# A change to a kernel

A Trainium2 kernel in raw Bass. Each change is traced through the code before it is run; then its result is given, and at the end why.

## The inputs

From the reference program:

~~~python
D_MODEL = 1024
BATCH = 1
SEQ = 512
DEPTH = 2
N_A = max(1, DEPTH // 2)
N_B = DEPTH - N_A
HGRN_HEADS = 8
HGRN_DK = D_MODEL // HGRN_HEADS
HGRN_DV = D_MODEL // HGRN_HEADS
HGRN_FDIM = HGRN_HEADS * HGRN_DK
HGRN_CHUNK = 16
SB_HEADS = 8
SB_HEAD_DIM = 128
SB_DIM = SB_HEADS * SB_HEAD_DIM
SB_QBLOCK = 128
PEER_HEADS = 4
PEER_NKEYS = 128
PEER_N = PEER_NKEYS * PEER_NKEYS
PEER_DK = 256
PEER_TOPK = 16
PEER_TOKEN_BLOCK = 128
NORM_EPS = 1e-6
DEPTH_2 = 1
CONV_CH = 512
CONV_WIDTH = 31
N_HEADS = 8
N_KV_HEADS = 2
HEAD_DIM = 64
WINDOW = 128
ATTN_BLOCK = 128
N_GROUPS = 4
EXPERTS_PER_GROUP = 8
N_EXPERTS = N_GROUPS * EXPERTS_PER_GROUP
EXPERT_TOP_K = 2
D_FF_EXPERT = 512
MOE_BLOCK = 128
Q_DIM = N_HEADS * HEAD_DIM
KV_DIM = N_KV_HEADS * HEAD_DIM
IN_COLS = 2 * CONV_CH + Q_DIM + 2 * KV_DIM + 2 * D_MODEL
_drawn_inputs = setup_inputs
def setup_inputs(seed=0):
    out = dict(first_inputs(seed))
    for name, value in second_inputs(seed + 1).items():
        if name != "x":
            out[name + "_2"] = value
    return out
def setup_inputs(seed=0):
    import zlib
    import numpy as np
    out = dict(_drawn_inputs(seed))
    spreads = {}
    factors = {'norm_mix_g': 3.157,
     'norm_ffn_g': 3.292,
     'hgrn_onorm_g': 2.845,
     'kv_ada_b': 3.149,
     'kv_norm_g': 3.787,
     'ln_conv_g_2': 2.969,
     'ln_conv_b_2': 3.198,
     'sinks_2': 3.951,
     'b_expert_2': 9.667,
     'b_group_2': 3.629}
    for name, (base, spread) in spreads.items():
        noise = np.random.default_rng([zlib.crc32(name.encode()), seed]).standard_normal(out[name].shape)
        drawn = base * np.exp(spread * noise) if base else spread * noise
        out[name] = __import__('jax').numpy.asarray(drawn.astype(out[name].dtype))
    for name, factor in factors.items():
        out[name] = (out[name] * factor).astype(out[name].dtype)
    return out
~~~

## The kernel

This version passes the check below. Parts that the changes do not touch are left out, as marked.

~~~python
import concourse.bass as bass
from concourse import mybir
from contextlib import ExitStack
F32 = mybir.dt.float32
I32 = mybir.dt.int32
U32 = mybir.dt.uint32
ALU = mybir.AluOpType
ACT = mybir.ActivationFunctionType
AXIS_X = mybir.AxisListType.X
P = 128
D = 1024
SEQ = 512
TT = SEQ // P
KD = D // P
# ... lines 15 to 24 left out
def build_program(nc, A, out):
    ctx = ExitStack()
    with ctx:
        sems = {}
        def sem(name):
            if name not in sems:
                sems[name] = ctx.enter_context(nc.semaphore(name))
            return sems[name]
# ... lines 33 to 42 left out
        arena = ctx.enter_context(nc.sbuf_tensor("arena", [P, WORDS], F32))
        psum = ctx.enter_context(nc.psum_tensor("psum", [P, 8, 512], F32))
        def mem(name, off, *dims, parts=(0, P), dt=None):
            pat, step = [], 1
            for d in reversed(dims):
                if isinstance(d, tuple):
                    pat.append([d[0], d[1]])
                    step = d[0] * d[1]
                else:
                    pat.append([step, d])
                    step *= d
            ap = bass.AP(arena, parts[0] * WORDS + layout[name] + off, [[WORDS, parts[1]]] + pat[::-1])
            return ap if dt is None else ap.bitcast(dt)
        def bank(b, off=0, *dims, parts=(0, P)):
            pat, step = [], 1
            for d in reversed(dims or (512,)):
                if isinstance(d, tuple):
                    pat.append([d[0], d[1]])
                    step = d[0] * d[1]
                else:
                    pat.append([step, d])
                    step *= d
            return bass.AP(psum, parts[0] * 4096 + b * 512 + off, [[4096, parts[1]]] + pat[::-1])
        ident = mem("ident", 0, P)
        ones = mem("ones", 0, P)
# ... lines 68 to 71 left out
        COL_SS, COL_RMS, COL_RSTD = 56, 60, 64
# ... lines 73 to 84 left out
        for hf in range(2):
# ... lines 86 to 94 left out
        for hf in range(2):
# ... lines 96 to 101 left out
        for hf in range(2):
# ... lines 103 to 139 left out
        def slot_free(sp, i):
# ... lines 141 to 146 left out
            else:
                hf = i >= marks["hgrn_in1"]
                sp.wait_ge(sem("a_pe"), a_pe(hf, A_LAST_USE[hf][i - marks[f"hgrn_in{int(hf)}"]]))
# ... lines 150 to 153 left out
        def w_arrived(pe, i):
# ... lines 155 to 167 stand in the diff
                chained[who] += 1
                ins.then_inc(sem(f"chain_{who}"), 1)
                eng.wait_ge(sem(f"chain_{who}"), chained[who])
            return link
# ... lines 172 to 175 left out
        H = lambda t, n0=0, n=D: mem("h", t * D + n0, n)
        MOD0 = dict(g1=("moda", 0), sh2=("moda", 1), sc2=("moda", 3), g2=("moda", 5))
        MOD1 = dict(g1=("moda", 0), sh2=("moda", 1), sc2=("moda", 3), g2=("t", 2))
        MODC = lambda n, k=0, w=1: mem("tiny", dict(shkv=0, sckv=8, sh1=16, sc1=24, sh1_0=64, sc1_0=72)[n] + k, w)
# ... lines 180 to 190 left out
        def setup_pool(pool):
# ... lines 192 to 194 left out
                               pattern=[[-1, P]], channel_multiplier=1).then_inc(sem("ident"), 1)
# ... lines 196 to 205 left out
            pool.wait_ge(sem("ident"), 1)
# ... lines 207 to 219 left out
                link(pool.tensor_copy(mem("cols", 72, 32, parts=(32 * q, 32)), mem("ident", 32 * q, 32, parts=(32 * q, 32))))
# ... lines 221 to 238 left out
        def setup_act(act):
            for at, n, row in ((0, 16, A["kv_ada_b"]), (16, 16, A["ada_b"][1, 0:2 * D]),
                               (32, 8, A["kv_norm_g"]), (40, 8, A["norm_mix_g"][1]), (96, 8, A["hgrn_onorm_g"][0])):
                act.dma_start(STAGED(at, n), row.rearrange("(k p) -> k p", p=P)).then_inc(sem("staged"), 16)
            x_half(act, 0)
            act.dma_start(KEYS_RAW, KEYS0).then_inc(sem("keys_in"), 16)
            act.dma_start(mem("r1", 0, 2 * D, parts=(0, 1)), A["norm_ffn_g"].rearrange("(a l) n -> a (l n)", a=1))\
                .then_inc(sem("gains_in"), 16)
            act.wait_ge(sem("columns"), 1)
            act.activation(mem("tiny", 104, KD), mem("tiny", 48, KD), ACT.Silu).then_inc(sem("c_silu"), 1)
            act.wait_ge(sem("lb"), 1)
            act.activation(mem("cols", COL_LB, 8), mem("cols", COL_L0, 8), ACT.Sigmoid).then_inc(sem("lb"), 1)
            act.wait_ge(sem("consts"), 1)
        def setup_dve(dve):
            dve.wait_ge(sem("turned_columns"), 1)
            dve.tensor_copy(mem("tiny", 0, 104), bank(0, 0, 104)).then_inc(sem("columns"), 1)
            dve.wait_ge(sem("columns"), 1)
            dve.tensor_tensor(mem("cols", COL_L0, 8), mem("tiny", 56, 8), mem("tiny", 88, 8), ALU.subtract)\
               .then_inc(sem("lb"), 1)
            dve.wait_ge(sem("c_silu"), 1)
            dve.tensor_copy(mem("tiny", 128, KD, 32), mem("tiny", 104, (1, KD), (0, 32))).then_inc(sem("c_silu"), 1)
            dve.wait_ge(sem("lb"), 2)
            dve.tensor_scalar(mem("cols", COL_OMLB, 8), mem("cols", COL_LB, 8), -1.0, 1.0, ALU.mult, ALU.add)
            dve.wait_ge(sem("consts"), 1)
        def setup_pe(pe):
            pe.wait_ge(sem("ident"), 1)
            pe.wait_ge(sem("staged"), 160)
            pe.transpose(bank(0, 0, 104), STAGED(0, 104), mem("ident", 0, 104, parts=(0, 104))).then_inc(sem("turned_columns"), 1)
            pe.wait_ge(sem("c_silu"), 2)
            pe.wait_ge(sem("consts"), 1)
        def last_norm_act(act):
            for t in range(TT):
                act.wait_ge(sem("combined"), 2 * (t + 1))
                act.activation(mem("t", 2 * D, D), H(t), ACT.Square,
                               accum_out=mem("cols", COL_SS + t, 1)).then_inc(sem("norm_sq"), 1)
                act.wait_ge(sem("norm_sq"), t + 1)
                act.activation(mem("cols", COL_RMS + t, 1), mem("cols", COL_SS + t, 1), ACT.Sqrt, scale=1.0 / D,
                               bias=col(COL_EPS)).then_inc(sem("norm_rms"), 1)
# ... lines 277 to 372 left out
                link(dve.tensor_tensor(oh[0], small(o_sel, (1, NSEL), (0, PK)), mem("iota", 0, (0, NSEL), (1, PK)), ALU.is_equal))
# ... lines 374 to 425 left out
            dve.tensor_copy(bank(XB0, 0, D), mem("r0", t % TT * D, D)).then_inc(sem("x_copied"), 1)
# ... lines 427 to 472 left out
                              mem("cols", 72, (0, GR), (0, GR), (1, 32)), ALU.mult).then_inc(sem("spread"), 1)
# ... lines 474 to 494 left out
        four = lambda name: [f"{name}{i}" for i in range(4)]
# ... lines 496 to 558 left out
        def mod_acc_dve(dve, j, link):
# ... lines 560 to 567 left out
            for k in range(1, KD):
                ins = dve.scalar_tensor_tensor(MOD_ACC(j), MOD_W(j)[:, k, :], C_COL(k), MOD_ACC(j), ALU.mult, ALU.add)
# ... lines 570 to 594 left out
        def mod_out_dve(dve, j, link):
# ... lines 596 to 600 left out
            if j in ROW_NO:
                dve.wait_ge(sem(f"mod_bias{j % 4}"), 16 * sum(i <= j and i % 4 == j % 4 for i in ROW_NO))
                ins = dve.scalar_tensor_tensor(MOD_ROW(j), bank(4 + j % 2, 0, 512, parts=(0, 1)), float(is_scale), MOD_ROW(j),
# ... lines 604 to 820 left out
            def out(i, c, b):
                w_arrived(pe, marks["hgrn_out0"] + c)
                did(matmuls(pe, bank(b), lambda k: head("X", k, i * P, P), lambda k: wslot(marks["hgrn_out0"] + c)[:, k, :], KD))
# ... lines 824 to 1156 left out
            def added(i, c, b):
                on_pe(f"o{i + 2 * c}")
                link(dve.tensor_tensor(bank(b), bank(b), mod(MOD0["g1"], 512 * c, 512), ALU.mult))
                return dve.tensor_tensor(H(i, 512 * c, 512), H(i, 512 * c, 512), bank(b), ALU.add)
# ... lines 1161 to 1163 left out
                link(dve.scalar_tensor_tensor(XN(i), H(i), mem("cols", COL_RSTD + i, 1), mod(MOD0["sc2"]), ALU.mult, ALU.mult))
# ... lines 1165 to 1259 left out
                link(dve.scalar_tensor_tensor(XN(t), H(t), mem("cols", COL_RSTD + t, 1), mod(rows["sc2"]), ALU.mult, ALU.mult))
# ... lines 1261 to 1348 left out
        def block_act(act, hf):
# ... lines 1350 to 1370 left out
            for k in range(KD):
                if k % 2 == 0:
                    on_pe(f"turn{k // 2}")
                did(act.activation(XA(hf, k), bank(k // 2, (k % 2) * 256, 256), ACT.Identity,
                                   scale=MODC("sckv", k), bias=MODC("shkv", k)))
# ... lines 1376 to 1434 left out
        CW, CC = 31, 4
        PADW = CW - 1 + SEQ
# ... lines 1437 to 1442 left out
        C_SMALL = CC * PADW + 10 * P
        CCOL = lambda c, r, n=1: mem("r6", C_SMALL + c * CROWS + r, n)
# ... lines 1445 to 1450 stand in the diff
        X6 = lambda hf, k, o=0, n=256: mem("r1", hf * 2 * D + k * 256 + o, n)
# ... lines 1452 to 1456 left out
        GA = lambda m, o=0, n=256: mem("r5", 2 * D + m * 256 + o, n)
# ... lines 1458 to 1464 stand in the diff
# ... lines 1465 to 1472 left out
        C_PE = [(four("turn") + ["g0", "g1", "a0", "a1", "q0", "q1", "kk", "vv"] + heads
# ... lines 1474 to 1480 stand in the diff
                 for norms, heads, last in (
                     (["sq5_0", "rms5_0", "sq5_1", "rms5_1", "sq6_0", "rms6_0", "sq6_1", "rms6_1"], apart(ACT_HEADS),
# ... lines 1483 to 1495 stand in the diff
# ... lines 1496 to 1505 left out
        def second_pe(pe, hf):
            on_act = lambda name: pe.wait_ge(sem("c_act"), c_act(hf, name))
            on_dve = lambda name: pe.wait_ge(sem("c_dve"), c_dve(hf, name))
            did = lambda ins: ins.then_inc(sem("c_pe"), 1)
            def turned_both(src):
                for b in range(4):
                    for k in (2 * b, 2 * b + 1):
                        for i in range(2):
                            last = pe.transpose(bank(b, (k % 2) * 256 + i * P, P), src(2 * hf + i, k), ident)
                    did(last)
# ... lines 1516 to 1656 left out
            if hf:
                def out(i, c):
# ... lines 1659 to 1679 stand in the diff
# ... lines 1680 to 1682 left out
# ... lines 1683 to 1690 stand in the diff
                did(matmuls(pe, bank(i, 0, NL), lambda k: GA(k, i * P, P), ROUTER, KD))
            yield
        def second_act(act, hf):
            on_pe = lambda name: act.wait_ge(sem("c_pe"), c_pe(hf, name))
            on_dve = lambda name: act.wait_ge(sem("c_dve"), c_dve(hf, name))
            on_self = lambda name: act.wait_ge(sem("c_act"), c_act(hf, name))
            did = lambda ins: ins.then_inc(sem("c_act"), 1)
            def rms(i, name, junk="r1"):
                t = 2 * hf + i
                did(act.activation(mem(junk, t * D, D), H(t), ACT.Square, accum_out=mem("cols", COL_SS + t, 1)))
                on_self(f"sq{name}{i}")
                did(act.activation(mem("cols", COL_RMS + t, 1), mem("cols", COL_SS + t, 1), ACT.Sqrt, scale=1.0 / D,
                                   bias=col(COL_EPS)))
# ... lines 1704 to 1717 left out
                act.activation(mem("r6", C_SMALL, CC * CROWS), bank(0, 0, CC * CROWS), ACT.Copy).then_inc(sem("conv_cols"), 1)
# ... lines 1719 to 1790 left out
# ... lines 1791 to 1802 stand in the diff
                rms(i, "7_", "r0")
# ... lines 1804 to 1812 left out
        def second_dve(dve, hf, link):
            on_pe = lambda name: dve.wait_ge(sem("c_pe"), c_pe(hf, name))
            on_act = lambda name: dve.wait_ge(sem("c_act"), c_act(hf, name))
            on_self = lambda name: dve.wait_ge(sem("c_dve"), c_dve(hf, name))
            did = lambda ins: ins.then_inc(sem("c_dve"), 1)
            rstd = lambda t: link(dve.reciprocal(mem("cols", COL_RSTD + t, 1), mem("cols", COL_RMS + t, 1)))
            def taps(seg):
                done = sum(n for s, n in TAP_SEGS[hf].items() if s < seg)
                for q in range(done, done + TAP_SEGS[hf].get(seg, 0)):
# ... lines 1822 to 1825 left out
                    else:
                        dve.wait_ge(sem("tap"), hf * len(TAPS) + q - CC + 1)
                        ins = dve.scalar_tensor_tensor(Y2(hf, c), CV(c, 256 * hf + i, 256), CCOL(c, i), Y2(hf, c), ALU.mult, ALU.add)
# ... lines 1829 to 1834 stand in the diff
                dve.memset(V_2(0), 0.0)
                dve.drain().then_inc(sem("conv_pad"), 1)
# ... lines 1837 to 1841 left out
                did(dve.scalar_tensor_tensor(H(t), H(t), mem("cols", COL_RSTD + t, 1), FINAL_ROW, ALU.mult, ALU.mult))
# ... lines 1843 to 1846 left out
                did(dve.tensor_scalar(mem("r0", t * D, D), H(t), mem("cols", COL_RSTD + t, 1), None, ALU.mult))
# ... lines 1848 to 1865 left out
            for b in range(2):
                on_pe(f"a{b}")
                on_act(f"g{b}")
                did(dve.tensor_tensor(mem("r6", 2 * b * PADW + CW - 1 + 256 * hf, (PADW, 2), 256), bank(2 + b, 0, 2, 256),
                                      mem("r0", hf * 2 * D + 2 * b * 256, 2, 256), ALU.mult))
# ... lines 1871 to 1876 stand in the diff
# ... lines 1877 to 1930 left out
            for b in range(4):
# ... lines 1932 to 1934 left out
# ... lines 1935 to 1940 stand in the diff
                rstd(t)
                did(dve.scalar_tensor_tensor(mem("r0", t * D, D), H(t), mem("cols", COL_RSTD + t, 1), FFN_ROW, ALU.mult, ALU.mult))
            if hf:
# ... lines 1944 to 1954 stand in the diff
                    add = dve.tensor_tensor(H(g % 2, 512 * (g // 2), 512), H(g % 2, 512 * (g // 2), 512), bank(g), ALU.add)
# ... lines 1956 to 1961 left out
# ... lines 1962 to 1970 stand in the diff
            act.wait_ge(sem("b_act"), b_act(1, "sc3"))
            got = lambda ins: ins.then_inc(sem("c_const"), 16)
            got(act.dma_start(mem("moda", 3 * D, 512, parts=(0, CW)), A["w_dw_2"][0].rearrange("w a c -> w (a c)")))
            for i, name in enumerate(("b_dw_2", "ln_conv_g_2", "ln_conv_b_2")):
                got(act.dma_start(mem("moda", 3 * D, 512, parts=(CW + i, 1)), A[name][0:1]))
# ... lines 1976 to 1987 stand in the diff
# ... lines 1988 to 2007 left out
        def rows_pe(pe):
# ... lines 2009 to 2039 left out
        def rows_act(act):
# ... lines 2041 to 2043 left out
            for w in range(TILES // 2):
# ... lines 2045 to 2054 left out
                for s in range(STEPS):
# ... lines 2056 to 2063 left out
                    for _ in range(segs_at(w, s)):
# ... lines 2065 to 2072 stand in the diff
                mod_acc_dve(dve, j, link)
# ... lines 2074 to 2134 left out
        def rows_pool(pool):
# ... lines 2136 to 2155 left out
        TOPE, FF = 2, 512
        SLOTS, MOST = 32, SEQ // 32
# ... lines 2158 to 2162 left out
        def zero_slots(pool):
            link = linker(pool, "pool")
            pool.wait_ge(sem("acc_used"), TILES)
            link(pool.memset(ZEROS, 0.0))
# ... lines 2167 to 2252 stand in the diff
        def e_slot(e, m):
# ... lines 2254 to 2265 left out
        YB = lambda b, parts=(0, P): mem("moda", (640, 3 * D)[b], 256, parts=parts)
# ... lines 2267 to 2275 stand in the diff
            for q in qs:
                e, m = EXPERT_ORDER[q]
                if q == 0:
                    sp.wait_ge(sem("u_used"), U_ALL(TILES - 1))
                    sp.wait_ge(sem("v_used"), V_ALL(TILES - 1))
                if (e, m) == (1, 1):
                    sp.wait_ge(sem("c_act"), c_act(1, "silu"))
                    sp.wait_ge(sem("c_pe"), c_pe(1, "ga3"))
                if (e, m) == (1, 2):
                    sp.wait_ge(sem("c_act"), c_act(1, "silu"))
                if (e, m) == (2, 0):
# ... lines 2287 to 2293 stand in the diff
        def experts_pe(pe):
            def placed():
                for t in range(TT):
                    for q in range(4):
                        last = pe.matmul(bank(1, 0, 256, parts=quarter(q)), lhsT=PLACED(t), rhs=mem("r0", t * D + q * 256, 256),
# ... lines 2299 to 2305 stand in the diff
                for m in range(2):
# ... lines 2307 to 2315 left out
                    pe.wait_ge(sem("one_hot"), g + 2)
# ... lines 2317 to 2331 left out
            pe.sem_inc(sem("x_mm"), 1)
            pe.wait_ge(sem("y_out"), total + 1)
            pe.sem_inc(sem("y_mm"), 1)
        def block_pairs(eng):
            eng.wait_ge(sem("paired"), 1)
            return eng.value_load(m2(M_PAIRS, 1, dt=I32)[0:1], min_val=NE // 2, max_val=MAXB // 2)
        def experts_act(act):
            n = block_pairs(act)
            with act.Fori(0, n) as i:
# ... lines 2341 to 2347 stand in the diff
            def one_hot():
                dve.tensor_scalar(TO_SLOT(), TO_SLOT(), -float(SLOTS), None, ALU.add)
# ... lines 2350 to 2357 stand in the diff
            link(dve.tensor_scalar(m2(M_PAIRS, 1), m2(M_INC + NE - 1, 1), 1.0, None, ALU.add))
# ... lines 2359 to 2368 stand in the diff
                    dve.wait_ge(sem("gate_up_mm"), 2 * i + (b + 1))
# ... lines 2370 to 2372 left out
                    dve.transpose(HT(), HM((1, NF), (NF, SLOTS))).then_inc(sem("hT"), 1)
                    dve.wait_ge(sem("x_mm"), 2 * i + (b + 2))
                    transposed()
                    equal().then_inc(sem("equal"), 1)
                    dve.wait_ge(sem("equal"), 2 * i + (b + 1))
                    one_hot()
                    dve.wait_ge(sem("y_mm"), 2 * i + (b + 1))
                    dve.wait_ge(sem(f"y_stored{b}"), i * 64 + 16)
                    dve.tensor_copy(YB(b), bank(4, 0, 256)).then_inc(sem("y_out"), 1)
        def experts_pool(pool):
            for b in range(2):
                pool.dma_start(mem("moda", 1536 + 64 * b, 64, parts=(0, 1)),
                               A["g_final_2"].rearrange("(a n) -> a n", a=1)[:, 0:64]).then_inc(sem(f"y_stored{b}"), 16)
            for b in range(2):
                pool.wait_ge(sem(f"y_stored{b}"), 16)
            pool.wait_ge(sem("cleared"), 16 * N_CLEAR)
# ... lines 2389 to 2400 left out
        def combine_pool(pool):
            for i in range(TT * TOPE):
# ... lines 2403 to 2410 stand in the diff
                dve.scalar_tensor_tensor(H(t), H(t), mem("cols", COL_RSTD + t, 1), LAST_ROW, ALU.mult, ALU.mult)\
                   .then_inc(sem("norm_xn"), 1)
            dve.wait_ge(sem("g_in"), 16)
            for t in range(TT):
                dve.wait_ge(sem(f"y_back{t}"), 16 * TOPE)
# ... lines 2416 to 2420 left out
                                             ALU.mult, ALU.add).then_inc(sem("combined"), 1)
# ... lines 2422 to 2436 stand in the diff
            setup_sp(sp)
            load_weights(sp)
            expert_weights_sp(sp, range(3, 3 * NE))
            for t in range(TT):
                sp.wait_ge(sem("norm_xn"), t + 1)
                sp.dma_start(out[0, t * P:(t + 1) * P, :], H(t)).then_inc(sem("stored"), 16)
# ... lines 2443 to 2470 stand in the diff
    "peer_subkeys", "peer_u", "peer_v", "final_norm_g", "g_mix_2", "w_in_2", "w_dw_2", "b_dw_2",
# ... lines 2472 to 2489 left out
~~~

## The check

Each version is built for the chip and then run in the instruction-level simulator with its race detector on. The run must end, and the outputs must be finite and agree with the reference within bounds. A version can fail by a data race, a semaphore race, a deadlock, NaN or inf, wrong values, a read of memory that it has not written, or a refusal by the build. The simulator fills memory that was never written with NaN and refuses most reads of bytes that still belong to an earlier tile.

## Change 1, to the kernel above

~~~diff
--- before.py
+++ after.py
@@ -155,13 +155,6 @@
             same = [j for j in range(i % 2, i + 1, 2) if (j in BESIDE_GATHERS) == (i in BESIDE_GATHERS)]
             n = len(same) + sum(c in same for c in (marks["attn_out0"], marks["attn_out1"]))
             pe.wait_ge(w_ready(i), 16 * n)
-        ENG = ("pe", "act", "dve", "pool")
-        def enter(eng, n):
-            if n:
-                for e in ENG:
-                    eng.wait_ge(sem(f"left_{e}"), n)
-        def leave(eng, who):
-            eng.drain().then_inc(sem(f"left_{who}"), 1)
         chained = {"dve": 0, "act": 0, "pool": 0}
         def linker(eng, who):
             def link(ins):
@@ -1445,6 +1438,7 @@
         st2 = lambda off, h, n=2: mem("r6", C_SMALL + 136 + (h % 2) * 64 + off, n)
         SINKS = lambda h=0, n=1: mem("r6", C_SMALL + 264 + h, n)
         MIX2C = lambda k=0, n=1: mem("r6", C_SMALL + 272 + k, n)
+        FFN2C = lambda *dims: mem("r6", C_SMALL + 280, *dims)
         CONV_ROWS = mem("moda", 3 * D, 512, parts=(0, CROWS))
         SQ2 = lambda c: mem("moda", 3 * D + c * 256, 256)
         FINAL_ROW, FFN_ROW, LAST_ROW = (mem("moda", i * D, D) for i in range(3))
@@ -1458,7 +1452,7 @@
         HEAD = lambda h: (64 * (h // 4), 64)
         NGRP, EPG = 4, 8
         NE = NGRP * EPG
-        NL = NGRP + NE
+        NL = EPG + NE
         LOGITS = lambda t: m2(M_LG + t * NL, NL)
         ATT2 = [(j, h) for j in range(AH + 2) for h in (j - 2, j - 1, j)]
         def by_head2(order):
@@ -1474,7 +1468,7 @@
                  + middle + four("mc") + last)
                 for heads, middle, last in ((apart(PE_HEADS), four("ma") + ["ln1", "ln2"], four("o") + four("turn7_") + ["lg0", "lg1"]),
                                             (beside(PE_HEADS, 1), ["ln1", "ma0", "ma1", "ln2", "ma2", "ma3"],
-                                             ["o0", "o2", "o1", "o3", "turn7_0", "turn7_1", "lg0", "turn7_2", "turn7_3", "lg1"]))]
+                                             ["o0", "o2", "o1", "turn7_00", "turn7_10", "o3", "turn7_01", "turn7_11", "lg0", "lg1"]))]
         C_ACT = [(norms + [f"x6_{k}" for k in range(KD)]
                   + ["g0", "g1", "q0", "q1", "kk", "vv"] + heads + four("ysq") + ["lnrms", "silu"]
                   + last)
@@ -1483,13 +1477,14 @@
                       ["sq7_0", "rms7_0", "sq7_1", "rms7_1"] + [f"x7_{k}" for k in range(KD)]),
                      (["sq5_0", "rms5_0", "sq6_0", "rms6_0", "sq5_1", "rms5_1", "sq6_1", "rms6_1"],
                       [n for n in beside(ACT_HEADS, 3) if n[:2] != "ga"] + four("ga") + four("sc"),
-                      ["sq7_0", "rms7_0", "x7_4", "x7_5", "sq7_1", "rms7_1", "x7_6", "x7_7"]))]
+                      ["x7_00", "x7_10", "sq7_0", "rms7_0", "x7_01", "sq7_1", "rms7_1", "xn1"]))]
         C_DVE = [(norms + ["cv0", "cv1"]
                   + by_head2(((1, "sec"), (0, "fs"), (0, "fm"))) + middle + four("mc")
-                  + last + ["lg0", "lg1"])
+                  + last)
                  for norms, middle, last in (
-                     (["h5_0", "h5_1", "raw0", "raw1"], four("ma") + ["cen", "nrm"], ["h0", "h1", "xn0", "xn1"]),
-                     (["h5_0", "raw0", "h5_1", "raw1"], ["cen", "ma0", "ma1", "nrm", "ma2", "ma3"], ["h0", "xn0", "h1", "xn1"]))]
+                     (["h5_0", "h5_1", "raw0", "raw1"], four("ma") + ["cen", "nrm"], ["h0", "h1", "xn0", "xn1", "lg0", "lg1"]),
+                     (["h5_0", "raw0", "h5_1", "raw1"], ["cen", "ma0", "ma1", "nrm", "ma2", "ma3"],
+                      ["p0", "p1", "h0", "xn0", "h1", "x7_11", "rs3", "lg0", "lg1"]))]
         c_pe, c_act, c_dve = by_half(C_PE), by_half(C_ACT), by_half(C_DVE)
         LN_BANKS = ((0, 1), (2, 4))
         C_LAST_USE = ["g1", "a1", "q1", "vv", "gc1", "gc3", "ga1", "ga3", "ma3", "mc3", "o1", "o3"]
@@ -1659,21 +1654,26 @@
                     if i == 0:
                         w_arrived(pe, first + 10 + c)
                     did(matmuls(pe, bank(2 * i + c), lambda k: GC(k, i * P, P), lambda k: wslot(first + 10 + c)[:, k, :], KD))
-                def turned_7(i):
-                    on_dve(f"xn{i}")
-                    for a in range(2):
-                        for j in range(4):
-                            last = pe.transpose(bank(4 + 2 * i + a, j * P, P), mem("r0", (2 + i) * D + (4 * a + j) * P, P), ident)
-                        did(last)
+                def turned_7(i, c):
+                    on_dve(("p0", "p1", "h0", "h1")[2 * c + i])
+                    for j in range(4):
+                        last = pe.transpose(bank(4 + 2 * i + c, j * P, P), H(2 + i, (4 * c + j) * P, P), ident)
+                    did(last)
                 def logits(i):
-                    on_act(("x7_5", "x7_7")[i])
+                    if i:
+                        on_dve("x7_11")
+                    else:
+                        on_act("x7_01")
                     did(matmuls(pe, bank(i, 0, NL), lambda k: GA(k, i * P, P), ROUTER, KD))
-                for c in range(2):
-                    for i in range(2):
-                        out(i, c)
-                turned_7(0)
+                out(0, 0)
+                out(1, 0)
+                out(0, 1)
+                turned_7(0, 0)
+                turned_7(1, 0)
+                out(1, 1)
+                turned_7(0, 1)
+                turned_7(1, 1)
                 logits(0)
-                turned_7(1)
                 logits(1)
                 return
             for g in range(4):
@@ -1683,8 +1683,8 @@
                 did(matmuls(pe, bank(g), lambda k: GC(k, (g % 2) * P, P), lambda k: wslot(i)[:, k, :], KD))
                 yield
             yield
-            on_dve("xn1")
-            turned_both(lambda t, k: mem("r0", t * D + k * P, P))
+            on_dve("h1")
+            turned_both(lambda t, k: H(t, k * P, P))
             yield
             on_act("x7_7")
             for i in range(2):
@@ -1791,12 +1791,18 @@
             for i in range(8):
                 yield
             if hf:
-                for i in range(2):
-                    on_dve(f"h{i}")
-                    rms(i, "7_", "r0")
-                    for a in range(2):
-                        on_pe(f"turn7_{2 * i + a}")
-                        did(act.activation(mem("r5", 2 * D + 4 * a * 256 + i * P, (256, 4), P), bank(4 + 2 * i + a, 0, 4, P), ACT.Copy))
+                def copied_7(i, c):
+                    on_pe(f"turn7_{i}{c}")
+                    did(act.activation(mem("r5", 2 * D + 4 * c * 256 + i * P, (256, 4), P), bank(4 + 2 * i + c, 0, 4, P), ACT.Copy))
+                copied_7(0, 0)
+                copied_7(1, 0)
+                on_dve("h0")
+                rms(0, "7_", "r0")
+                copied_7(0, 1)
+                on_dve("h1")
+                rms(1, "7_", "r0")
+                on_dve("rs3")
+                did(act.activation(mem("r0", 3 * D, D), H(3), ACT.Copy, scale=mem("cols", COL_RSTD + 3, 1)))
                 return
             for i in range(2):
                 on_dve(f"h{i}")
@@ -1829,6 +1835,9 @@
                     ins.then_inc(sem("tap"), 1)
             if hf == 0:
                 dve.wait_ge(sem("c_const"), 16 * C_LOADS)
+                dve.memset(m2(M_ROUTER + NGRP, (NL, KD), EPG - NGRP), 0.0)
+                link(dve.memset(m2(M_ROUTER + KD * NL + NGRP, EPG - NGRP), -3e38))
+                dve.tensor_tensor(m2(M_ROUTER, KD, NL), m2(M_ROUTER, KD, NL), FFN2C((1, KD), (0, NL)), ALU.mult)
                 dve.wait_ge(sem("window"), 1)
                 dve.memset(mem("r6", 0, (PADW, CC), CW - 1), 0.0)
                 dve.memset(K_2(0, P), 0.0)
@@ -1871,6 +1880,8 @@
                 yield
             for i in range(3) if hf else range(1, 11):
                 taps(7 + i)
+                if (hf, i) == (1, 0):
+                    choose_dve(dve, 0, 2, link)
                 yield
             for j in range(AH + 2):
                 h = j - 1
@@ -1935,6 +1946,9 @@
                 link(dve.tensor_tensor(GC(2 * b, 0, 512), GC(2 * b, 0, 512), bank(b), ALU.mult))
                 did(dve.tensor_tensor(GC(2 * b, 0, 512), GC(2 * b, 0, 512), GA(2 * b, 0, 512), ALU.add))
                 yield
+            def logits(i):
+                t = 2 * hf + i
+                did(dve.scalar_tensor_tensor(LOGITS(t), bank(i, 0, NL), mem("cols", COL_RSTD + t, 1), RB, ALU.mult, ALU.add))
             def normed_7(i):
                 t = 2 * hf + i
                 on_act(f"rms7_{i}")
@@ -1944,11 +1958,22 @@
                 def added(i, c):
                     on_pe(f"o{2 * i + c}")
                     return dve.tensor_tensor(H(2 + i, 512 * c, 512), H(2 + i, 512 * c, 512), bank(2 * i + c), ALU.add)
-                added(0, 0)
-                added(1, 0)
+                did(added(0, 0))
+                did(added(1, 0))
+                did(added(0, 1))
+                normed_7(0)
+                did(added(1, 1))
+                on_pe("turn7_11")
+                did(dve.tensor_copy(mem("r5", 2 * D + 4 * 256 + P, (256, 4), P), bank(7, 0, 4, P)))
+                on_act("rms7_1")
+                did(dve.reciprocal(mem("cols", COL_RSTD + 3, 1), mem("cols", COL_RMS + 3, 1)))
                 for i in range(2):
-                    did(added(i, 1))
-                    normed_7(i)
+                    on_pe(f"lg{i}")
+                    on_self("rs3")
+                    logits(i)
+                    on_self(f"lg{i}")
+                    choose_dve(dve, 2 + i, 1, link)
+                return
             else:
                 for g in range(4):
                     on_pe(f"o{g}")
@@ -1962,9 +1987,9 @@
             yield
             for i in range(2):
                 on_pe(f"lg{i}")
-                did(dve.tensor_tensor(LOGITS(2 * hf + i), bank(i, 0, NL), RB, ALU.add))
-            yield
-        C_LOADS = 12
+                logits(i)
+            yield
+        C_LOADS = 13
         def second_loads(act):
             act.wait_ge(sem("b_dve"), b_dve(1, "xn1"))
             act.wait_ge(sem("b_pe"), b_pe(1, "sc3"))
@@ -1976,12 +2001,13 @@
             got(act.dma_start(FINAL_ROW, A["final_norm_g"].rearrange("(a n) -> a n", a=1).broadcast_to([P, D])))
             got(act.dma_start(FFN_ROW, A["g_ffn_2"][0:1].broadcast_to([P, D])))
             got(act.dma_start(MIX2C(0, KD), A["g_mix_2"][0].rearrange("(k p) -> p k", p=P), allow_slow_non_contiguous=True))
+            got(act.dma_start(FFN2C(KD), A["g_ffn_2"][0].rearrange("(k p) -> p k", p=P), allow_slow_non_contiguous=True))
             got(act.dma_start(SINKS(0, AH), A["sinks_2"][0:1].broadcast_to([P, AH])))
             got(act.dma_start(m2(M_ROUTER, (NL, KD), NGRP), A["w_group_2"][0].rearrange("(k p) n -> p k n", p=P),
                               allow_slow_non_contiguous=True))
-            got(act.dma_start(m2(M_ROUTER + NGRP, (NL, KD), NE), A["w_expert_2"][0].rearrange("(k p) n -> p k n", p=P)))
+            got(act.dma_start(m2(M_ROUTER + EPG, (NL, KD), NE), A["w_expert_2"][0].rearrange("(k p) n -> p k n", p=P)))
             got(act.dma_start(m2(M_ROUTER + KD * NL, NGRP), A["b_group_2"][0:1].broadcast_to([P, NGRP])))
-            got(act.dma_start(m2(M_ROUTER + KD * NL + NGRP, NE), A["b_expert_2"][0:1].broadcast_to([P, NE])))
+            got(act.dma_start(m2(M_ROUTER + KD * NL + EPG, NE), A["b_expert_2"][0:1].broadcast_to([P, NE])))
         STEPS = 4 * NS
         SEGS = 35
         seg_step = lambda i: (1 + int(i * 1.35) if i < 13 else 19 + int((i - 13) * 1.4) if i < 23 else 32 + int((i - 23) * 1.2))
@@ -2065,8 +2091,7 @@
                         next(block)
             for _ in second_act(act, 1):
                 pass
-        def rows_dve(dve):
-            link = linker(dve, "dve")
+        def rows_dve(dve, link):
             block = first_dve(dve, 0, link)
             next(block)
             for j in range(4):
@@ -2167,86 +2192,94 @@
             for i in range(N_CLEAR):
                 pool.dma_start(y_slots[i * P:(i + 1) * P, :], ZEROS).then_inc(sem("cleared"), 16)
         m2 = lambda off, *dims, dt=None: mem("moda", 4 * D + off, *dims, dt=dt)
-        (M_LG, M_GP, M_GM, M_GI, M_GF, M_OG, M_PG, M_EI, M_EM, M_EX, M_EXF, M_W, M_ID) = (
-            1800, 160, 192, 224, 256, 260, 276, 280, 312, 344, 376, 384, 392)
+        (M_LG, M_GS, M_GM, M_GI, M_GF, M_OG, M_PG, M_EI, M_EM, M_EX, M_EXF, M_W, M_ID) = (
+            1840, 160, 192, 224, 256, 260, 276, 280, 312, 344, 376, 384, 392)
         (M_OH, M_A, M_CNT, M_NB, M_INC, M_BS, M_PB, M_DEST, M_DSTI, M_NBI, M_BSI, M_TOT, M_D1, M_R) = (
             400, 656, 784, 816, 848, 880, 912, 1040, 1048, 1056, 1088, 1120, 1124, 1128)
         M_ROUTER = 1472
         ROUTER = lambda k: m2(M_ROUTER + k * NL, NL)
         RB = m2(M_ROUTER + KD * NL, NL)
-        M_ENDI = 1408
         M_BIG = 1152
+        def choose_dve(dve, t0, n, link):
+            T = range(t0, t0 + n)
+            for t in T:
+                last = dve.max(m2(M_GM + t * 8, 8), m2(M_LG + t * NL, EPG))
+            link(last)
+            for t in T:
+                last = dve.max_index(m2(M_GI + t * 8, 8, dt=U32), m2(M_GM + t * 8, 8), m2(M_LG + t * NL, EPG))
+            link(last)
+            link(dve.tensor_copy(m2(M_GF + t0, n), m2(M_GI + t0 * 8, (8, n), dt=U32)))
+            link(dve.tensor_tensor(m2(M_OG + t0 * NGRP, n, NGRP), m2(M_GF + t0, (1, n), (0, NGRP)), mem("iota", 0, (0, n), (1, NGRP)),
+                                   ALU.is_equal))
+            link(dve.tensor_tensor(m2(M_BIG + t0 * NE, n, NGRP, EPG), m2(M_LG + t0 * NL + EPG, (NL, n), (EPG, NGRP), (1, EPG)),
+                                   m2(M_OG + t0 * NGRP, (NGRP, n), (1, NGRP), (0, EPG)), ALU.mult))
+            link(dve.tensor_reduce(m2(M_EI + t0 * EPG, n, EPG), m2(M_BIG + t0 * NE, (NE, n), (1, EPG), (EPG, NGRP)), AXIS_X, ALU.add))
+            for t in T:
+                last = dve.max(m2(M_EM + t * 8, 8), m2(M_EI + t * 8, 8))
+            link(last)
+            for t in T:
+                last = dve.max_index(m2(M_EX + t * 8, 8, dt=U32), m2(M_EM + t * 8, 8), m2(M_EI + t * 8, 8))
+            link(last)
+            link(dve.tensor_copy(m2(M_EXF + t0 * TOPE, n, TOPE), m2(M_EX + t0 * 8, (8, n), (1, TOPE), dt=U32)))
+            link(dve.scalar_tensor_tensor(m2(M_ID + t0 * TOPE, n, TOPE), m2(M_GF + t0, (1, n), (0, TOPE)), float(EPG),
+                                          m2(M_EXF + t0 * TOPE, n, TOPE), ALU.mult, ALU.add))
+            link(dve.tensor_tensor(m2(M_OH + t0 * TOPE * NE, n * TOPE, NE), m2(M_ID + t0 * TOPE, (1, n * TOPE), (0, NE)),
+                                   mem("iota", 0, (0, n * TOPE), (1, NE)), ALU.is_equal))
+            dve.tensor_tensor(m2(M_A + t0 * NE, n, NE), m2(M_OH + t0 * TOPE * NE, (TOPE * NE, n), NE),
+                              m2(M_OH + (t0 * TOPE + 1) * NE, (TOPE * NE, n), NE), ALU.add).then_inc(sem("chosen"), 1)
+        A2 = lambda t, n: m2(M_A + t * NE, n * NE)
+        PREFIX = lambda t, n: bank(4, t * NE, n * NE)
         def route2_pe(pe):
-            pe.wait_ge(sem("chosen"), 1)
-            pe.matmul(bank(4, 0, TT * NE), lhsT=mem("before", 0, P), rhs=m2(M_A, TT * NE), start=True, stop=False,
-                      skip_group_check=True)
+            pe.wait_ge(sem("chosen"), 2)
+            pe.matmul(PREFIX(0, 3), lhsT=mem("before", 0, P), rhs=A2(0, 3), start=True, stop=False, skip_group_check=True)
             for t in range(TT):
-                last = pe.matmul(bank(4, (t + 1) * NE, (TT - t) * NE), lhsT=ones, rhs=m2(M_A, (TT - t) * NE), start=False,
-                                 stop=t == TT - 1, skip_group_check=True)
-            last.then_inc(sem("counted"), 1)
+                n = min(3, TT - t)
+                pe.matmul(PREFIX(t + 1, n), lhsT=ones, rhs=A2(0, n), start=False, stop=False, skip_group_check=True)
+            pe.wait_ge(sem("chosen"), 3)
+            pe.matmul(PREFIX(3, 1), lhsT=mem("before", 0, P), rhs=A2(3, 1), start=False, stop=True, skip_group_check=True)
+            pe.matmul(PREFIX(TT, 1), lhsT=ones, rhs=A2(3, 1), start=False, stop=True, skip_group_check=True).then_inc(sem("counted"), 1)
         def route2_act(act):
+            act.wait_ge(sem("g_shift"), 1)
             act.dma_start(LAST_ROW, A["g_final_2"].rearrange("(a n) -> a n", a=1).broadcast_to([P, D])).then_inc(sem("g_in"), 16)
-            act.wait_ge(sem("g_shift"), 1)
-            act.activation(m2(M_BIG, TT * NGRP), m2(M_BIG, TT * NGRP), ACT.Exp).then_inc(sem("g_exp"), 1)
+            act.activation(m2(M_GS, TT * NGRP), m2(M_GS, TT * NGRP), ACT.Exp).then_inc(sem("g_exp"), 1)
             act.wait_ge(sem("g_shift"), 2)
             act.activation(m2(M_D1, TT), m2(M_D1, TT), ACT.Exp).then_inc(sem("g_exp"), 1)
-        def route2_dve(dve):
-            link = linker(dve, "dve")
-            link(dve.memset(m2(M_GP, TT, EPG), -3e38))
-            link(dve.tensor_copy(m2(M_GP, (EPG, TT), NGRP), m2(M_LG, (NL, TT), NGRP)))
-            for t in range(TT):
-                last = dve.max(m2(M_GM + t * 8, 8), m2(M_GP + t * EPG, EPG))
-            link(last)
-            for t in range(TT):
-                last = dve.max_index(m2(M_GI + t * 8, 8, dt=U32), m2(M_GM + t * 8, 8), m2(M_GP + t * EPG, EPG))
-            link(last)
-            dve.tensor_tensor(m2(M_BIG, TT, NGRP), m2(M_LG, (NL, TT), NGRP), m2(M_GM, (8, TT), (0, NGRP)), ALU.subtract)\
+        def last_rows_pool(pool):
+            pool.wait_ge(sem("c_act"), c_act(1, "xn1"))
+            pool.tensor_tensor(mem("r0", 3 * D, D), mem("r0", 3 * D, D), FFN_ROW, ALU.mult).then_inc(sem("last_rows"), 1)
+        def route2_dve(dve, link):
+            dve.tensor_tensor(m2(M_GS, TT, NGRP), m2(M_LG, (NL, TT), NGRP), m2(M_GM, (8, TT), (0, NGRP)), ALU.subtract)\
                .then_inc(sem("g_shift"), 1)
-            link(dve.tensor_copy(m2(M_GF, TT), m2(M_GI, (8, TT), dt=U32)))
-            link(dve.tensor_tensor(m2(M_OG, TT, NGRP), m2(M_GF, (1, TT), (0, NGRP)), mem("iota", 0, (0, TT), (1, NGRP)), ALU.is_equal))
-            dve.wait_ge(sem("g_exp"), 1)
-            link(dve.tensor_reduce(m2(M_PG, TT), m2(M_BIG, TT, NGRP), AXIS_X, ALU.add))
+            dve.tensor_tensor(m2(M_D1, TT), m2(M_EM + 1, (8, TT)), m2(M_EM, (8, TT)), ALU.subtract).then_inc(sem("g_shift"), 1)
+            dve.wait_ge(sem("counted"), 1)
+            link(dve.tensor_tensor(mem("moda", 3 * D + 256, TT, SLOTS), bank(4, 0, (NE, TT), (0, SLOTS)), mem("iota", 0, (0, TT), (1, SLOTS)),
+                                   ALU.is_equal))
+            dve.tensor_tensor(ONE_HOT, mem("moda", 3 * D + 256, TT, SLOTS), m2(M_A, (NE, TT), (0, SLOTS)), ALU.mult)\
+               .then_inc(sem("one_hot"), 1)
+            link(dve.tensor_scalar(m2(M_CNT, NE), bank(4, TT * NE, NE), 1.0, SLOTS - 1.0, ALU.max, ALU.add))
+            link(dve.tensor_copy(m2(M_BSI, NE, dt=U32), m2(M_CNT, NE)))
+            link(dve.tensor_single_scalar(m2(M_NBI, NE, dt=U32), m2(M_BSI, NE, dt=U32), 5, ALU.logical_shift_right))
+            link(dve.tensor_copy(m2(M_NB, NE), m2(M_NBI, NE, dt=U32)))
+            link(dve.tensor_tensor_scan(m2(M_INC, NE), mem("ones", 0, NE), m2(M_NB, NE), 0.0, ALU.mult, ALU.add))
+            link(dve.tensor_tensor(m2(M_BS, NE), m2(M_INC, NE), m2(M_NB, NE), ALU.subtract))
+            dve.tensor_copy(m2(M_BSI, NE, dt=I32), m2(M_BS, NE))
+            dve.tensor_copy(m2(M_TOT, 1, dt=I32), m2(M_INC + NE - 1, 1)).then_inc(sem("blocks"), 1)
+        def shares_dve(dve, link):
+            dve.wait_ge(sem("g_exp"), 2)
+            link(dve.tensor_reduce(m2(M_PG, TT), m2(M_GS, TT, NGRP), AXIS_X, ALU.add))
             link(dve.reciprocal(m2(M_PG, TT), m2(M_PG, TT)))
-            link(dve.tensor_tensor(m2(M_BIG, TT, NGRP, EPG), m2(M_LG + NGRP, (NL, TT), (EPG, NGRP), (1, EPG)),
-                                   m2(M_OG, (NGRP, TT), (1, NGRP), (0, EPG)), ALU.mult))
-            link(dve.tensor_reduce(m2(M_EI, TT, EPG), m2(M_BIG, (NE, TT), (1, EPG), (EPG, NGRP)), AXIS_X, ALU.add))
-            for t in range(TT):
-                last = dve.max(m2(M_EM + t * 8, 8), m2(M_EI + t * 8, 8))
-            link(last)
-            for t in range(TT):
-                last = dve.max_index(m2(M_EX + t * 8, 8, dt=U32), m2(M_EM + t * 8, 8), m2(M_EI + t * 8, 8))
-            link(last)
-            link(dve.tensor_copy(m2(M_EXF, TT, TOPE), m2(M_EX, (8, TT), (1, TOPE), dt=U32)))
-            link(dve.scalar_tensor_tensor(m2(M_ID, TT, TOPE), m2(M_GF, (1, TT), (0, TOPE)), float(EPG), m2(M_EXF, TT, TOPE),
-                                          ALU.mult, ALU.add))
-            link(dve.tensor_tensor(m2(M_OH, TT * TOPE, NE), m2(M_ID, (1, TT * TOPE), (0, NE)), mem("iota", 0, (0, TT * TOPE), (1, NE)),
-                                   ALU.is_equal))
-            dve.tensor_tensor(m2(M_A, TT, NE), m2(M_OH, (TOPE * NE, TT), NE), m2(M_OH + NE, (TOPE * NE, TT), NE), ALU.add)\
-               .then_inc(sem("chosen"), 1)
-            dve.tensor_tensor(m2(M_D1, TT), m2(M_EM + 1, (8, TT)), m2(M_EM, (8, TT)), ALU.subtract).then_inc(sem("g_shift"), 1)
-            dve.wait_ge(sem("g_exp"), 2)
             link(dve.tensor_scalar(m2(M_R, TT), m2(M_D1, TT), 1.0, None, ALU.add))
             link(dve.reciprocal(m2(M_R, TT), m2(M_R, TT)))
             link(dve.tensor_tensor(m2(M_R, TT), m2(M_R, TT), m2(M_PG, TT), ALU.mult))
             dve.tensor_copy(m2(M_W, (TOPE, TT)), m2(M_R, TT))
             dve.tensor_tensor(m2(M_W + 1, (TOPE, TT)), m2(M_R, TT), m2(M_D1, TT), ALU.mult)
-            dve.wait_ge(sem("counted"), 1)
-            link(dve.tensor_copy(m2(M_CNT, NE), bank(4, TT * NE, NE)))
-            link(dve.tensor_scalar(m2(M_EI, MOST), mem("iota", 0, MOST), float(SLOTS), None, ALU.mult))
-            link(dve.tensor_tensor(m2(M_BIG, NE, MOST), m2(M_CNT, (1, NE), (0, MOST)), m2(M_EI, (0, NE), (1, MOST)), ALU.is_gt))
-            link(dve.tensor_reduce(m2(M_NB, NE), m2(M_BIG, NE, MOST), AXIS_X, ALU.add))
-            link(dve.tensor_scalar(m2(M_NB, NE), m2(M_NB, NE), 1.0, None, ALU.max))
-            link(dve.tensor_tensor_scan(m2(M_INC, NE), mem("ones", 0, NE), m2(M_NB, NE), 0.0, ALU.mult, ALU.add))
-            link(dve.tensor_tensor(m2(M_BS, NE), m2(M_INC, NE), m2(M_NB, NE), ALU.subtract))
-            dve.tensor_copy(m2(M_NBI, NE, dt=I32), m2(M_NB, NE))
-            dve.tensor_copy(m2(M_BSI, NE, dt=I32), m2(M_BS, NE))
-            dve.tensor_copy(m2(M_ENDI, NE, dt=I32), m2(M_INC, NE))
-            dve.tensor_copy(m2(M_TOT, 1, dt=I32), m2(M_INC + NE - 1, 1))
+        def slots_dve(dve, link):
             link(dve.scalar_tensor_tensor(m2(M_PB, TT, NE), m2(M_BS, (0, TT), (1, NE)), float(SLOTS), bank(4, 0, TT, NE),
                                           ALU.mult, ALU.add))
             link(dve.tensor_tensor(m2(M_BIG, TT, TOPE, NE), m2(M_OH, TT, TOPE, NE), m2(M_PB, (NE, TT), (0, TOPE), (1, NE)), ALU.mult))
             link(dve.tensor_reduce(m2(M_DEST, TT * TOPE), m2(M_BIG, TT * TOPE, NE), AXIS_X, ALU.add))
             dve.tensor_copy(m2(M_DSTI, TT * TOPE, dt=U32), m2(M_DEST, TT * TOPE))
+            link(dve.tensor_scalar(TO_SLOT(), m2(M_DEST, TT * TOPE), -float(SLOTS), None, ALU.add))
         GATE_AT, UP_AT, DOWN_AT = ("r2", "r5", "w0"), ("r3", "r6", "w1"), ("r4", "r1")
         GATE_UP = lambda e, k, j: mem(GATE_AT[e % 3], k * FF + j * P, (REG, 2), P)
         DOWN = lambda e, f, q: mem(DOWN_AT[e % 2], f * D + q * 256, 256)
@@ -2267,9 +2300,9 @@
         M_PAIRS = 1132
         ONE_HOT = mem("moda", 896, TT, SLOTS)
         PLACED = lambda t: mem("moda", 896 + t * SLOTS, SLOTS)
-        EQUAL = mem("moda", 1024, TT * TOPE, SLOTS)
-        EQUAL_K = lambda k: mem("moda", 1024 + k * SLOTS, (TOPE * SLOTS, TT), SLOTS)
-        TO_SLOT = lambda *dims: mem("moda", 1280, *(dims or (TT * TOPE,)))
+        EQUAL = mem("moda", 3 * D + 256, TT * TOPE, SLOTS)
+        EQUAL_K = lambda k: mem("moda", 3 * D + 256 + k * SLOTS, (TOPE * SLOTS, TT), SLOTS)
+        TO_SLOT = lambda *dims: mem("moda", 3 * D + 512, *(dims or (TT * TOPE,)))
         EARLY = [(0, 0), (0, 1), (0, 2), (1, 1), (1, 2), (2, 0), (2, 1), (1, 0)]
         EXPERT_ORDER = EARLY + [(2, 2)] + [(e, m) for e in range(3, NE) for m in range(3)]
         def expert_weights_sp(sp, qs):
@@ -2287,7 +2320,7 @@
                     sp.wait_ge(sem("c_pe"), c_pe(1, "o3"))
                 if (e, m) == (1, 0):
                     sp.wait_ge(sem("c_dve"), c_dve(1, "lg1"))
-                    sp.wait_ge(sem("c_act"), c_act(1, "x7_7"))
+                    sp.wait_ge(sem("c_act"), c_act(1, "x7_01"))
                 if e >= 2 and (m == 2 or e >= 3):
                     sp.wait_ge(sem("expert_done"), e - (1 if m == 2 else 2))
                 sp.dma_start(mem(e_slot(e, m), 0, KD * FF), (eg, eu, ed)[m][e]).then_inc(sem(f"expert_{e_slot(e, m)}"), 16)
@@ -2299,7 +2332,9 @@
                                          start=t == 0, stop=t == TT - 1, skip_group_check=True)
                 last.then_inc(sem("x_mm"), 1)
             pe.wait_ge(sem("one_hot"), 1)
+            pe.wait_ge(sem("last_rows"), 1)
             placed()
+            pe.wait_ge(sem("blocks"), 1)
             for e in range(NE):
                 nb = pe.value_load(m2(M_NBI + e, 1, dt=I32)[0:1], min_val=1, max_val=MOST)
                 bs = pe.value_load(m2(M_BSI + e, 1, dt=I32)[0:1], min_val=0, max_val=MAXB - 1)
@@ -2341,7 +2376,7 @@
                 for b in range(2):
                     act.wait_ge(sem("gate_up_mm"), 2 * i + (b + 1))
                     act.activation(SG, bank(2, 0, P), ACT.Silu).then_inc(sem("silu"), 1)
-        def experts_dve(dve):
+        def experts_dve(dve, link):
             def equal():
                 return dve.tensor_tensor(EQUAL, TO_SLOT((1, TT * TOPE), (0, SLOTS)), mem("iota", 0, (0, TT * TOPE), (1, SLOTS)),
                                          ALU.is_equal)
@@ -2350,8 +2385,9 @@
                 dve.tensor_tensor(ONE_HOT, EQUAL_K(0), EQUAL_K(1), ALU.add).then_inc(sem("one_hot"), 1)
             def transposed():
                 dve.transpose(XBT(), bank(1, 0, (1, KD), (KD, SLOTS))).then_inc(sem("xbT"), 1)
-            link = linker(dve, "dve")
-            link(dve.tensor_copy(TO_SLOT(), m2(M_DEST, TT * TOPE)))
+            dve.wait_ge(sem("x_mm"), 1)
+            transposed()
+            slots_dve(dve, link)
             link(equal())
             one_hot()
             dve.sem_inc(sem("y_out"), 1)
@@ -2359,10 +2395,7 @@
             link(dve.tensor_copy(m2(M_PAIRS + 1, 1, dt=U32), m2(M_PAIRS, 1)))
             dve.tensor_single_scalar(m2(M_PAIRS, 1, dt=U32), m2(M_PAIRS + 1, 1, dt=U32), 1, ALU.logical_shift_right)\
                .then_inc(sem("paired"), 1)
-            dve.wait_ge(sem("x_mm"), 1)
-            transposed()
-            link(equal())
-            one_hot()
+            shares_dve(dve, link)
             n = block_pairs(dve)
             with dve.Fori(0, n) as i:
                 for b in range(2):
@@ -2403,8 +2436,7 @@
                 pool.indirect_dma_start(BACK(i), None, y_slots,
                                         bass.IndirectOffsetOnAxis(ap=m2(M_DSTI + i, 1, dt=U32), axis=0))\
                     .then_inc(sem(f"y_back{i // TOPE}"), 16)
-        def combine_dve(dve):
-            link = linker(dve, "dve")
+        def combine_dve(dve, link):
             def normed(t):
                 dve.wait_ge(sem("norm_rms"), t + 1)
                 link(dve.reciprocal(mem("cols", COL_RSTD + t, 1), mem("cols", COL_RMS + t, 1)))
@@ -2422,15 +2454,6 @@
                 if t:
                     normed(t - 1)
             normed(TT - 1)
-        nothing = lambda eng: None
-        PHASES = []
-        def phase(pe=nothing, act=nothing, dve=nothing, pool=nothing):
-            PHASES.append(dict(pe=pe, act=act, dve=dve, pool=pool))
-        phase(lambda pe: (setup_pe(pe), rows_pe(pe)), lambda act: (setup_act(act), rows_act(act)),
-              lambda dve: (setup_dve(dve), rows_dve(dve)), lambda pool: (setup_pool(pool), rows_pool(pool)))
-        phase(route2_pe, route2_act, route2_dve)
-        phase(experts_pe, lambda act: (experts_act(act), last_norm_act(act)), lambda dve: (experts_dve(dve), combine_dve(dve)),
-              lambda pool: (experts_pool(pool), combine_pool(pool)))
         block = ctx.enter_context(nc.Block())
         @block.sync
         def _(sp):
@@ -2443,28 +2466,32 @@
             sp.wait_ge(sem("stored"), 16 * TT)
         @block.tensor
         def _(pe):
-            for n, p in enumerate(PHASES):
-                enter(pe, n)
-                p["pe"](pe)
-                leave(pe, "pe")
+            setup_pe(pe)
+            rows_pe(pe)
+            route2_pe(pe)
+            experts_pe(pe)
         @block.scalar
         def _(act):
-            for n, p in enumerate(PHASES):
-                enter(act, n)
-                p["act"](act)
-                leave(act, "act")
+            setup_act(act)
+            rows_act(act)
+            route2_act(act)
+            experts_act(act)
+            last_norm_act(act)
         @block.vector
         def _(dve):
-            for n, p in enumerate(PHASES):
-                enter(dve, n)
-                p["dve"](dve)
-                leave(dve, "dve")
+            link = linker(dve, "dve")
+            setup_dve(dve)
+            rows_dve(dve, link)
+            route2_dve(dve, link)
+            experts_dve(dve, link)
+            combine_dve(dve, link)
         @block.gpsimd
         def _(pool):
-            for n, p in enumerate(PHASES):
-                enter(pool, n)
-                p["pool"](pool)
-                leave(pool, "pool")
+            setup_pool(pool)
+            rows_pool(pool)
+            last_rows_pool(pool)
+            experts_pool(pool)
+            combine_pool(pool)
 _INS = [
     "x", "c", "ada_w", "ada_b", "norm_mix_g", "norm_ffn_g", "hgrn_w_in", "hgrn_lb_logits", "hgrn_onorm_g",
     "hgrn_w_out", "kv_ada_w", "kv_ada_b", "kv_norm_g", "kv_w", "sb_w_q", "sb_w_out", "peer_w_q",
~~~

### Trace

1. Inventory, in diff order.
- `enter`/`leave` and their `left_*` semaphores go.
- `FFN2C` is added in r6 at C_SMALL+280.
- `NL` goes from 36 to 40.
- The name lists for PE, ACT and DVE change in half 1.
- PE now transposes H itself, per `turn7_{i}{c}`, in banks 4 to 7.
- ACT copies three of the four pieces and writes `xn1` in r0. DVE copies the fourth.
- The router is padded and multiplied by the gain, and `choose_dve` is split 2+1+1.
- `C_LOADS` becomes 13.
- The m2 offsets move, and prefix counting in bank 4 is split.
- `last_rows_pool` is new, on r0 and FFN_ROW.
- Block counts use a shift. `EQUAL` and `TO_SLOT` move to moda 3D.
- The SP wait becomes `x7_01`.
- The phases become straight calls.

2. Do the half-1 counters match? PE issues out(0,0)=o0, out(1,0)=o2, out(0,1)=o1, turn7_00, turn7_10, o3, turn7_01, turn7_11, lg0, lg1, exactly the list. ACT issues x7_00, x7_10, sq7_0, rms7_0, x7_01, sq7_1, rms7_1, xn1, as listed. DVE issues p0, p1, h0, xn0, h1, x7_11, rs3, lg0, lg1, as listed. No cycle appears: rs3 needs rms7_1, which needs h1; h1 needs only o3.

3. Are the transposes fed? `("p0", "p1", "h0", "h1")[2 * c + i]` gives p0 for (0,0), p1 for (1,0), h0 for (0,1) and h1 for (1,1). Each is the add into that half row. `normed_7` writes r0, not H. Logits 0 needs x7_00 and x7_01, and the later ACT count covers both. Logits 1 needs x7_10, covered by the wait already made for x7_01, and x7_11 from DVE. Banks 0 and 1 were released by p0 and h0.

4. Is the padded router right? Memsets fill columns 4..7 of each 40-wide row; the bias pad is -3e38. The link on the second memset covers the earlier one in the FIFO. The multiply reads `FFN2C((1, KD), (0, NL))`, loaded by one of 13 `got` DMAs (12 plus one). A padded logit is 0·rstd - 3e38, finite, and never wins. Logits are raw·rstd + bias, which equals the former normalised product. Router ends at 1472+320=1792, RB at 1832, M_LG runs 1840..2000, so they are disjoint.

5. Does the split choice read complete logits? Tiles 0 and 1 were written by DVE in half 0, and linked DVE instructions such as the reciprocals follow before step 7 of half 1. Tiles 2 and 3 have `on_self(f"lg{i}")`. For t0=3, n=1, M_OH starts at 400+192 and M_A at 656+96; both end inside their regions. M_BIG takes 1152+96..1280.

6. Prefix counts in bank 4. The first matmul clears the bank's bits and writes columns 0..95. The t=0 matmul covers 32..127: it adds on 32..95 and overwrites on 96..127. t=1 covers 64..159, t=2 covers 96..159, t=3 covers 128..159. After the third `chosen`, A3 joins columns 96..127 through `before` and 128..159 through `ones`. Block 4 holds A0+A1+A2+A3, as wanted. ACT's read of bank 4 (x7_00) precedes lg0 on PE. DVE reads only after `counted`. The counts hold.

7. Could PE's y matmul overwrite bank 4 while `slots_dve` still reads the prefixes? `dve.sem_inc(sem("y_out"), 1)` comes after the linked slot work. The PE wait before a y matmul lies in lines left out; its end form `y_out >= total + 1` fits that protocol, but those lines are not visible.

8. Block counts: (max(count,1)+31)>>5 is 1 for 0 to 32 and 2 for 33, so the ceiling is right. PE loads them after `blocks`, whose increment follows both M_NBI and M_BSI. The first one-hot is expert 0's prefix compared with 0..31, times A, which is expert 0's first block. It is rewritten only after `x_mm` reaches 1.

9. ACT and weights. `g_shift` 1 precedes the LAST_ROW load and the first Exp; `shares_dve` waits `g_exp` 2. The r5 overwrite for (1,0) waits lg1, so both the DVE and ACT copies have been consumed. The new EQUAL is moda 3328..3583, TO_SLOT 3584..3591, and YB(1) 3072..3327: disjoint. Other expert tiles are in left-out lines.

10. FFN_ROW is moda 1024..2047. Who reads it last? `pool.tensor_tensor(mem("r0", 3 * D, D), mem("r0", 3 * D, D), FFN_ROW, ALU.mult).then_inc(sem("last_rows"), 1)`. It waits for xn1, itself behind rs3 and so behind DVE's xn0. r0 is safe, because PE waits `last_rows`.

11. What does Pool issue next? The block calls `experts_pool(pool)` at once. Its first instruction is `pool.dma_start(mem("moda", 1536 + 64 * b, 64, parts=(0, 1)), ...)`. For b=0 it writes words 1536..1599 of partition 0, for b=1 1600..1663. Both ranges lie inside 1024..2047, which the multiply reads on partitions 0..127. The overlap is 128 words on partition 0.

12. Does anything order them? `last_rows` is waited only by PE. The first Pool wait after the multiply is on `y_stored{b}`, after both DMAs are issued. Formerly `leave` drained every engine and `enter` waited for all four `left_*`, and Pool had no reader of FFN_ROW. The Trainium skill's GPSIMD Engine Reference states that completion gates whatever waits on the semaphore and does not hold back the next Pool instruction. Core 0 may in practice finish its share before generating descriptors, but that is not a completion wait covering the whole instruction. The kernel itself waits `b_act(1, "sc3")` on ACT before ACT's loads into moda. Here the read and the DMA write have no such edge.

13. Remaining removed barriers: Pool's DSTI read comes after `paired`, which follows the linked slot work. M_W is written and read on DVE. XBT is written after `x_mm`, hence after `last_rows`. No second fault appears in the printed lines.

14. Weighing: arithmetic, counters and bank use hold. The unordered pair is Pool's read of FFN_ROW against Pool's own DMA writes at moda 1536..1663, met before the expert loop. The data would often survive by timing, so values should be right, and a detector would report the pair unless it treats Pool's queue order as completion for a later DMA write. The forecast is a data race, with that doubt kept.

Verdict before the run: it fails with a data race (chance of passing: 38 in 100).

### Result

The version failed with a data race.

~~~text
RaceCondition: Single-core race (core 0)
WRITE(arena) without proper synchronization with prior op READ(arena) which is Pool instruction #1191, but this WRITE is only synchronized with Pool instructions through #1174. The current op is SDMA packets on SWDGE queue 0 (qPoolDynamic) engines 0,1,2,3,4,5,6,7,8,9,10,11,12,13,14,15 (#1146 on engine 0).
Prior Instruction I-17817 :  PL TensorTensor wait:S[c_act]>=144 out=[dt.float32@arena_set+21504:[[53056, 128], [1, 1024]]] in=[dt.float32@arena_set+21504:[[53056, 128], [1, 1024]], dt.float32@arena_set+13312:[[53056, 128], [1, 1024]]] op=AluOpType.mult  update:S[last_rows]++1
Current Instruction I-17818 :  PL DMACopy out=[dt.float32@arena_set+13824:[[53056, 1], [4, 16], [1, 4]]] in=[dt.float32@in_g_final_2_dram_set:[[4, 16], [1, 1], [1, 4]]] queue=qPoolDynamic mode=Copy oob_is_err=True cce_op=AluOpType.bypass single_packet=False ant_dge_precooked=False  update:S[y_stored0]+=16
~~~

## Trying a fix

Steps 10 to 12 found it. The READ, Pool #1191 (I-17817), is step 10's multiply; arena +13312 is FFN_ROW. The WRITE, I-17818 on qPoolDynamic, is step 11's b=0 DMA: +13824 is 512 words on. Pool lacks its own completion wait before it.

~~~diff
--- before.py
+++ after.py
@@ -2248,4 +2248,5 @@
             pool.wait_ge(sem("c_act"), c_act(1, "xn1"))
             pool.tensor_tensor(mem("r0", 3 * D, D), mem("r0", 3 * D, D), FFN_ROW, ALU.mult).then_inc(sem("last_rows"), 1)
+            pool.wait_ge(sem("last_rows"), 1)
         def route2_dve(dve, link):
             dve.tensor_tensor(m2(M_GS, TT, NGRP), m2(M_LG, (NL, TT), NGRP), m2(M_GM, (8, TT), (0, NGRP)), ALU.subtract)\
~~~

The wait holds Pool until the whole multiply completes, so both y_stored DMAs come after its read of FFN_ROW. DVE's earlier read is already ordered through rs3 and xn1. The count is 1 and nothing before the multiply waits for the `y_stored` DMAs, so no cycle appears. PE's wait on last_rows still holds. What remains is a second fault in the expert phase, where removed barriers meet left-out tiles and waits; it looks less likely than a pass. Chance of passing: 77 in 100.

The patched version passed the check.

The pass confirms that the missing wait was the fault this check met. It does not show a chip's behaviour, since the patched version was not run on one. The patch cures the race: both `y_stored` DMAs, b=1 as well as b=0, now follow the multiply's completion. It gives up only their overlap with the multiply. The same wait at the head of `experts_pool`, before its first loop, would serve as well.

## Why change 1 failed

The rule is that a semaphore wait orders a later access after a Pool instruction's completion, while place in Pool's queue does not. It comes from the message and the Trainium skill's GPSIMD Engine Reference. Before the change Pool had no such multiply, and `enter` waited on every engine's `left_*` before the experts phase.

Chip harm is unclear. Partition 0 belongs to core 0, and the Trainium skill's page "DMA: Bandwidth & Descriptors" puts descriptor generation on cores 0 and 1, so core 0 likely finishes its share first. That is not a guarantee.

The trace in hindsight. The trace's forecast of a data race was right, and steps 11 and 12 decided it.

Step 2 is false in "h1 needs only o3". `did(added(1, 1))` follows `normed_7(0)` on DVE, so it also stands behind `rms7_0`, which needs h0. There is still no cycle.

Steps 7 and 9 leaned on left-out lines and said so. Step 13's "comes after `paired`" for Pool also rests on unprinted lines, without saying so. The patched version, which adds one wait and changes nothing else, settles those doubts for the check. It does not settle step 14's "values should be right" for the failing version, which was not run past the race.

To carry over. When phase barriers are removed and a Pool compute instruction is added, compare every operand range with the destinations of the Pool DMAs that follow it, and its output range with their sources too. An overlap needs an ordering wait or an explicit drain. Place on the same queue is not a wait on the instruction's completion semaphore.
